# Conditioned block: Hyena/GLA mixer, RWKV mixer, two feed-forwards, final norm

A Trainium2 kernel in Tile, and a series of changes to it. Each change is traced through the code, then its result is given.

The kernel runs four sublayers over 256 tokens of width 2048, with the residual stream in the SBUF tile `self.x` and most large products built from three float32r matmuls of high and low parts. Weight blocks arrive by DMA in the pools `wp`, `wq` and `wx`, are split into `wh` and `wl`, and their products accumulate in one-bank PSUM tiles of the pools `mm` and `ps`; `residual` reads the tiles passed to it back. In `rwkv`, `self.x` is spilled to `xs` and its pool closed, and Python generators for linear streams, key lanes and pair chains are interleaved by `weave`, which fixes the code order. The outputs of the 16 pairs go to `yd`, and `rw_o` is partly accumulated from there while the last pairs are still running. Tile orders readers after writers, gives out the slots of each tag in code order and releases a tile after all its accessors.

## The inputs

The reference program's inputs, by name, type and shape:

~~~text
x: float32 [1, 256, 2048]
c: float32 [1, 2048]
mix_norm_g: float32 [1, 2048]
mix_ada_w: float32 [1, 2048, 6144]
mix_ada_b: float32 [1, 6144]
ab_w_in: float32 [1, 2048, 6176]
ab_w_out: float32 [1, 2048, 2048]
hy_conv_w: float32 [1, 3, 3072]
hy_conv_b: float32 [1, 3072]
hy_ffn_w1: float32 [1, 33, 64]
hy_ffn_b1: float32 [1, 64]
hy_freq1: float32 [1, 64]
hy_ffn_w2: float32 [1, 64, 64]
hy_ffn_b2: float32 [1, 64]
hy_freq2: float32 [1, 64]
hy_ffn_w3: float32 [1, 64, 4096]
hy_decay: float32 [1, 4096]
hy_skip: float32 [1, 2, 1024]
gla_up: float32 [1, 2, 16, 512]
gla_up_b: float32 [1, 2, 512]
gla_norm_g: float32 [1, 1024]
tm_norm_g: float32 [1, 2048]
tm_ada_w: float32 [1, 2048, 6144]
tm_ada_b: float32 [1, 6144]
rw_mu: float32 [1, 6, 2048]
rw_w_r: float32 [1, 2048, 2048]
rw_w_k: float32 [1, 2048, 2048]
rw_w_v: float32 [1, 2048, 2048]
rw_w0: float32 [1, 2, 2048]
rw_w1: float32 [1, 2, 2048, 96]
rw_w2: float32 [1, 2, 96, 2048]
rw_a0: float32 [1, 2, 2048]
rw_a1: float32 [1, 2, 2048, 96]
rw_a2: float32 [1, 2, 96, 2048]
rw_g1: float32 [1, 2048, 256]
rw_g2: float32 [1, 256, 2048]
rw_k_k: float32 [1, 2048]
rw_k_a: float32 [1, 2048]
rw_r_k: float32 [1, 32, 64]
rw_gn_g: float32 [1, 2048]
rw_gn_b: float32 [1, 2048]
rw_w_o: float32 [1, 2048, 2048]
ffn_norm_g: float32 [2, 2048]
ffn_ada_w: float32 [2, 2048, 6144]
ffn_ada_b: float32 [2, 6144]
ffn_w1: float32 [2, 2048, 8192]
ffn_w2: float32 [2, 8192, 2048]
final_norm_g: float32 [2048]
~~~

## The kernel

This version passes the check below. Parts that the changes do not touch are left out, as marked.

~~~python
import math
from contextlib import ExitStack
import numpy as np
import concourse.bass as bass
from concourse import mybir
F32 = mybir.dt.float32
F32R = mybir.dt.float32r
AF = mybir.ActivationFunctionType
ALU = mybir.AluOpType
AX = mybir.AxisListType
PSUM = bass.MemoryType.PSUM
P = 128
T = 256
D = 2048
KT = D // P
NB = 512
KG = 4
FF = 8192
EPS = 1e-6
SUBS = ("mix", "f0", "tm", "f1")
FP, FX = 1, 8
ADA = (("mix", 0), ("mix", 1), ("mix", 2), ("f0", 0), ("f0", 1), ("tm", 0), ("tm", 1), ("f0", 2), ("f1", 0), ("f1", 1), ("tm", 2), ("f1", 2))
RATE = {"mix": 5.0, "f0": 2.2, "tm": 2.0, "f1": 2.0}
HA, HB, HN, HT = 100, 100, 0, 0
BG, IV, CH, MT, B0, M0, M1, WO, LD = 6, 12, 7, 6, 2, 4, 4, 15, 4
def _weight_blocks(w):
    k, n = w.shape
    return w.reshape(k // (KG * P), KG, P, n // NB, NB).transpose(3, 0, 2, 1, 4)
def _cols(v):
    return np.asarray(v).reshape(-1, P).T
class _Pack:
    def __init__(self):
        self.parts, self.at, self.n = [], {}, 0
    def add(self, name, a):
        full = np.zeros((P, a.shape[1]), np.float32)
        full[: a.shape[0]] = a
        self.parts.append(full)
        self.at[name] = (self.n, a.shape[1])
        self.n += a.shape[1]
    def array(self):
        return np.concatenate(self.parts, axis=1)
def _hyena_constants():
# ... lines 43 to 54 left out
    g[T] = alt / (2 * T)
    tiles = lambda a: np.concatenate(np.split(a, a.shape[0] // P, axis=0), axis=1).astype(np.float32)
    tl = np.linspace(0.0, 1.0, T, dtype=np.float32)
    w = ((2.0 * math.pi / T) * np.arange(T, dtype=np.float32)).astype(np.float32)
    bands = np.linspace(1e-4, 15, 16, dtype=np.float32)
    a = (bands[:, None] * w[None, :]).astype(np.float32).astype(np.float64)
    z = np.concatenate([tl[None, :], np.cos(a), -np.sin(a)], axis=0).astype(np.float32)
    return {"F": tiles(f), "G": tiles(g), "Fim0": tiles(kim), "Fa0": tiles(kre), "zT": z, "nt": -_cols(tl)}
def _block_tri(c, strict, rev):
    i = np.arange(P)
    same = (i[:, None] // c) == (i[None, :] // c)
    d = i[None, :] - i[:, None]
    if rev:
        d = -d
    return (same & (d > 0 if strict else d >= 0)).astype(np.float32)
def _gla_constants():
    o = {}
    for d in range(2):
        m = _block_tri(64, False, d == 1)
        o[f"tri{d}"] = m / 16.0
        o[f"gm{d}"] = m
    return o
def _rwkv_constants():
    o = {}
    for d in range(2):
        st = _block_tri(64, True, d == 1)
        inc = _block_tri(64, False, d == 1)
        o[f"cum{d}"] = np.concatenate([st, inc], axis=1) * np.float32(-0.606531)
        st64, inc64 = st[:64, :64], inc[:64, :64]
# ... lines 84 to 179 left out
class Build:
    def __init__(self, ctx, tc, A, out, at, stages=None, dbg=None):
        self.ctx, self.tc, self.nc, self.A, self.out, self.at = ctx, tc, tc.nc, A, out, at
        self.stages = stages or SUBS + ("final",)
        self.dbg = dbg or {}
        self.n = 0
        self.label = "io"
    def name(self, s="t"):
        self.n += 1
        return f"{self.label}_{s}_{self.n}"
    def t(self, pool, shape, tag, bufs=None, dt=F32):
        return pool.tile(list(shape), dt, name=self.name(tag), tag=tag, bufs=bufs)
    def pool(self, ctx, name, bufs=1, **kw):
        return ctx.enter_context(self.tc.tile_pool(name=name, bufs=bufs, **kw))
    def dump(self, key, ap):
        if key in self.dbg:
            self.nc.sync.dma_start(self.dbg[key], ap)
    def run(self):
        nc, ctx, A = self.nc, self.ctx, self.A
        self.const = self.pool(ctx, "const")
        self.wp = self.pool(ctx, "wp", bufs=3)
        self.nsplit = 0
        self.due, self.rate = 0.0, 0.0
        self.pool_share = ()
        self.acc = self.pool(ctx, "acc", bufs=2)
        self.small = self.pool(ctx, "small", bufs=2)
        self.tmp = self.pool(ctx, "tmp", bufs=4)
        self.wstack = ctx.enter_context(ExitStack())
        self.open_work()
        self.mm = self.pool(ctx, "mm", bufs=4, space=PSUM)
        self.ps = self.pool(ctx, "ps", bufs=4, space=PSUM)
        npv = A["pv"].shape[1]
        self.pv = self.t(self.const, [P, npv], "pv")
        nc.sync.dma_start(self.pv, A["pv"])
        self.xstack = ctx.enter_context(ExitStack())
        self.ones = self.t(self.const, [P, P], "ones")
        nc.vector.memset(self.ones, 1.0)
        self.ones_r = self.t(self.const, [P, P], "ones_r", dt=F32R)
        nc.scalar.copy(self.ones_r, self.ones)
        self.ident = self.v("ident")
        self.s = self.t(self.const, [P, KT], "s")
        th = self.t(self.small, [P, KT], "th")
        nc.scalar.activation(th, self.v("c"), AF.Tanh, scale=0.5)
        nc.vector.tensor_scalar(th, th, 0.5, 0.5, ALU.mult, ALU.add)
        nc.vector.tensor_tensor(self.s, th, self.v("c"), ALU.mult)
        self.queue = [q for q in ADA if q[0] in self.stages]
        self.ada_done, self.ada_out, self.ahead = {}, {}, None
        self.gen = self.ada_all()
        self.ss = {}
        if self.stages[0] != "mix":
            self.load_x()
        for s in SUBS:
            if s in self.stages:
                self.label = s
                self.rate = RATE[s]
                if s[0] == "f":
                    self.ffn(s)
                elif s == "mix":
                    self.mix()
                else:
                    self.rwkv()
        self.final()
    def load_x(self):
        self.open_x(self.A["x"].rearrange("(j p) d -> p j d", p=P))
        self.ssq = self.t(self.small, [P, 2, 4], "ssq")
        for j in range(2):
            for b in range(4):
                self.square_sum(j, b)
    def open_work(self):
        self.hp = self.pool(self.wstack, self.name("hp"), bufs=4, reuse_waits="tile")
        self.ws = self.pool(self.wstack, self.name("ws"), bufs=3, reuse_waits="tile")
    def open_x(self, src):
        self.x = self.t(self.pool(self.xstack, self.name("xp"), side="right", reuse_waits="tile"), [P, 2, D], "x")
        self.nc.scalar.dma_start(self.x, src)
    def v(self, name):
        o, n = self.at[name]
        return self.pv[:, o : o + n]
    def ada_all(self):
        units = [(s, third, b, g) for s, third in self.queue for b in range(4) for g in range(KT // KG)]
        if ("mix", 1) in self.queue:
            n = 8 * KT // KG
            units[:n] = sorted(units[:n], key=lambda u: u[2])
        def load(s, third, b, g):
            w = self.t(self.wp, [P, KG, NB], "w")
            self.nc.sync.dma_start(w, self.A["ada_" + s][4 * third + b, g])
            return w
# ... lines 266 to 271 left out
    def bg(self, n=1):
        for _ in range(n):
            if self.ahead not in (None, self.label) or next(self.gen, None) is None:
                return False
        return True
    def bg_gen(self, n):
        for _ in range(n):
            if self.bg():
                yield 1
    def need(self, s, third, b=3):
        while self.ada_done.get((s, third), -1) < b:
            self.bg()
        return self.ada_out[(s, third)]
# ... lines 285 to 321 left out
    def square_sum(self, j, b):
        junk = self.t(self.tmp, [P, NB], "u")
        self.nc.scalar.activation(junk, self.x[:, j, b * NB : (b + 1) * NB], AF.Square, accum_out=self.ssq[:, j, b : b + 1])
    def rstd(self, total, n, eps, shape):
        nc = self.nc
        v = self.t(self.small, shape, "rv")
# ... lines 328 to 337 left out
    def row_rstd(self):
        nc = self.nc
        tot = self.t(self.small, [P, 2], "tot")
        nc.vector.tensor_reduce(tot, self.ssq, AX.X, ALU.add)
        return self.rstd(tot, D, EPS, [P, 2])
    def norm_t(self, s, split=True):
        h, step = self.norm_steps(s, split)
        for b in range(4):
            step(b)
        return (lambda k: [a[:, k % 8, :] for a in h[k // 8]]) if split else h
    def norm_steps(self, s, split=True):
        nc = self.nc
        r = self.row_rstd()
# ... lines 351 to 357 left out
        def step(b):
            sh, gs = self.need(s, 0, b), self.need(s, 1, b)
            for k2 in range(2 * b, 2 * b + 2):
                pt = self.t(self.ps, [P, 2, T], "ps")
                for q in range(2):
                    k = 2 * k2 + q
                    for j in range(2):
                        nc.tensor.matmul(pt[:, q, j * P : (j + 1) * P], lhsT=self.x[:, j, k * P : (k + 1) * P], rhs=dg[:, j, :], start=True, stop=True)
                if not split:
                    for q in range(2):
                        k = 2 * k2 + q
                        o = h[k // 8][:, k % 8, :]
                        if q == 0:
                            nc.scalar.activation(o, pt[:, q, :], AF.Identity, bias=sh[:, k : k + 1], scale=gs[:, k : k + 1])
                        else:
                            nc.vector.tensor_scalar(o, pt[:, q, :], gs[:, k : k + 1], sh[:, k : k + 1], ALU.mult, ALU.add)
                    continue
                u = self.t(self.tmp, [P, 2, T], "u")
                hi, lo = (a[:, 2 * k2 % 8 : 2 * k2 % 8 + 2, :] for a in h[k2 // 4])
                for q in range(2):
                    k = 2 * k2 + q
                    nc.scalar.activation(hi[:, q, :], pt[:, q, :], AF.Identity, bias=sh[:, k : k + 1], scale=gs[:, k : k + 1])
                    nc.vector.tensor_scalar(u[:, q, :], pt[:, q, :], gs[:, k : k + 1], sh[:, k : k + 1], ALU.mult, ALU.add)
                nc.gpsimd.tensor_tensor(lo, u, hi, ALU.subtract)
        return h, step
    def split(self, a, hi, lo, eng=None):
        self.nc.scalar.copy(hi, a)
        (eng or self.nc.vector).tensor_tensor(lo, a, hi, ALU.subtract)
    def parts(self, w, nj=2):
        n = w.shape[1]
        for i in range(0, n, n // 2):
            a = w[:, i : i + n // 2]
            wh, wl = [self.t(self.ws, [P, n // 2, w.shape[2]], t, dt=F32R) for t in ("wh", "wl")]
            self.nsplit += 1
            self.split(a, wh, wl, self.nc.gpsimd if self.nsplit % 8 in self.pool_share else None)
            for j in range(n // 2):
                yield i + j, wh[:, j, :], wl[:, j, :]
    def load(self, name, n, g, pools):
        p = pools[self.n % len(pools)]
        w = self.t(p, [P, KG, NB], "w")
        self.nc.sync.dma_start(w, self.A[name][n, g])
        self.due += self.rate
        while self.due >= 1.0:
            self.due -= 1.0
            self.bg()
        return w
    def prod(self, out, l, r, start, stop):
        mm = self.nc.tensor.matmul
        mm(out, lhsT=l[0], rhs=r[0], start=start, stop=False)
        mm(out, lhsT=l[0], rhs=r[1], start=False, stop=False)
        mm(out, lhsT=l[1], rhs=r[0], start=False, stop=stop)
    def feat_steps(self, name, n, act, pools):
        pt = [self.t(self.mm, [P, 2, T], "mm") for _ in range(2)]
        def step(g):
            w = self.load(name, n, g, pools)
            for j, wh, wl in self.parts(w):
                k = g * KG + j
                for q in range(4):
                    c = slice(q * P, (q + 1) * P)
                    self.prod(pt[q // 2][:, q % 2, :], (wh[:, c], wl[:, c]), act(k), k == 0 and q % 2 == 0, k == KT - 1 and q % 2 == 1)
        return pt, step
    def feat_block(self, name, n, act, pools):
        pt, step = self.feat_steps(name, n, act, pools)
        for g in range(KT // KG):
            step(g)
        return pt
    def tok_block(self, name, n, ks, act, pools, pt=None, last=True):
        first = pt is None
        pt = pt or [self.t(self.mm, [P, NB], "mm") for _ in range(2)]
        for g in range(ks[0] // KG, ks[1] // KG):
            w = self.load(name, n, g, pools)
            for j, wh, wl in self.parts(w):
                k = g * KG + j
                hi, lo = act(k)
                for m in range(2):
                    c = slice(m * P, (m + 1) * P)
                    self.prod(pt[m], (hi[:, c], lo[:, c]), (wh, wl), first and k == ks[0], last and k == ks[1] - 1)
        return pt
    def residual(self, s, n, pt, last=True):
        nc = self.nc
        gate = self.need(s, 2)
        sl = slice(n * NB, (n + 1) * NB)
        if n == 0 and last:
            self.ssq = self.t(self.small, [P, 2, 4], "ssq")
        for m in range(2):
            u = self.t(self.tmp, [P, NB], "u")
            nc.vector.tensor_tensor(u, pt[m], gate[:, sl], ALU.mult)
            nc.vector.tensor_tensor(self.x[:, m, sl], self.x[:, m, sl], u, ALU.add)
            if last:
                self.square_sum(m, n)
    def hc(self, name):
        o, n = self.at["hc"][name]
        return self.hcv[:, o : o + n]
    def sine(self, ps, b, f):
        nc = self.nc
        pool = self.tmp
        y = self.t(pool, [64, T], "u")
        nc.vector.tensor_scalar(y, ps, self.hc(b)[:64], self.hc(f)[:64], ALU.add, ALU.mult)
        n = self.t(pool, [64, T], "u")
        magic = 12582912.0
# ... lines 458 to 467 left out
    def filters(self, bp, spec):
        nc, A = self.nc, self.A
        ps = self.t(self.ps, [64, T], "ps")
        nc.tensor.matmul(ps, lhsT=self.hc("hy_w1")[:33], rhs=self.hc("zT")[:33], start=True, stop=True)
        f = self.sine(ps, "hy_ffn_b1", "hy_freq1")
        ps = self.t(self.ps, [64, T], "ps")
        nc.tensor.matmul(ps, lhsT=self.hc("hy_w2")[:64], rhs=f, start=True, stop=True)
        f = self.sine(ps, "hy_ffn_b2", "hy_freq2")
        F, Fi, Fa = self.hc("F"), self.hc("Fim0"), self.hc("Fa0")
        yield 1
# ... lines 478 to 525 left out
    def spectral(self, bp, src, k, cb):
        nc = self.nc
        F = self.hc("F")
# ... lines 529 to 548 left out
    def short_conv(self, bp, pt, n):
        nc = self.nc
        u = self.t(bp, [P, 4, T], "b")
        for q in range(4):
            c = n * 4 + q
            w = [self.v(f"cw{j}")[:, c : c + 1] for j in range(3)]
            src = pt[q // 2][:, q % 2, :]
            nc.scalar.activation(u[:, q, :], src, AF.Identity, bias=self.v("cb")[:, c : c + 1], scale=w[1])
            nc.vector.scalar_tensor_tensor(u[:, q, 1:], src[:, : T - 1], w[0], u[:, q, 1:], ALU.mult, ALU.add)
            nc.vector.scalar_tensor_tensor(u[:, q, : T - 1], src[:, 1:], w[2], u[:, q, : T - 1], ALU.mult, ALU.add)
        return u
    def to_time(self, bp, u):
        nc = self.nc
        o = self.t(bp, [P, 2, NB], "b")
        for tt in range(2):
            pt = self.t(self.ps, [P, NB], "ps")
            for q in range(4):
                nc.tensor.transpose(pt[:, q * P : (q + 1) * P], u[:, q, tt * P : (tt + 1) * P], self.ident)
            nc.scalar.copy(o[:, tt, :], pt)
        return o
    def spectrum(self, spec, o):
        while len(spec) <= o:
            next(self.fil, None)
        return spec[o]
    def hyena(self, bp, yp, spec, lhs, cb, first):
        nc = self.nc
        G = self.hc("G")
# ... lines 576 to 596 left out
    def gla(self, bp, yp, lhs):
        nc, A = self.nc, self.A
        H = 4
# ... lines 600 to 669 left out
        S = {}
# ... lines 671 to 686 left out
        G = [self.t(bp, [P, 1024], "b") for _ in range(2)]
# ... lines 688 to 727 left out
        return out
    def mix(self):
        nc = self.nc
        with ExitStack() as st:
            self.lp = self.pool(st, "lp")
            bp = self.pool(st, "bp", bufs=15, reuse_waits="tile")
            n = self.A["hc"].shape[1]
            self.hcv = self.t(self.lp, [P, n], "hc")
            nc.scalar.dma_start(self.hcv, self.A["hc"])
# ... lines 737 to 739 left out
            self.fil = self.filters(bp, spec)
            h, norm = self.norm_steps("mix")
            lhs = lambda k: [a[:, k % 8, :] for a in h[k // 8]]
            self.rate = 0.0
            sw = st.enter_context(ExitStack())
            wq = self.pool(sw, "wq")
            first = [self.feat_steps("w_in", n, lhs, [wq]) for n in (0, 2)]
            for b in range(4):
                while self.ada_done.get(("mix", 1), -1) < b:
                    next(self.fil, None)
                    self.bg(n=6)
                norm(b)
                self.bg(n=2)
                first[0][1](b)
                self.bg(n=2)
                first[1][1](b)
            self.rate = RATE["mix"]
            sw.close()
            self.xstack.close()
            yp = self.pool(st, "yp", bufs=4, reuse_waits="tile")
            y = [self.hyena(bp, yp, spec, lhs, cb, first) for cb in range(2)]
            y += self.gla(bp, yp, lhs)
            yh = [[self.t(self.hp, [P, KT // 2, T], "h", dt=F32R) for _ in range(2)] for _ in range(2)]
            for i in range(4):
                if "y" in self.dbg:
                    nc.sync.dma_start(self.dbg["y"][:, 4 * i : 4 * i + 4, :], y[i])
                for q in range(0, 4, 2):
                    c = slice(i % 2 * 4 + q, i % 2 * 4 + q + 2)
                    self.split(y[i][:, q : q + 2, :], *(a[:, c, :] for a in yh[i // 2]))
            yl = lambda k: [a[:, k % 8, :] for a in yh[k // 8]]
        self.open_x(self.A["x"].rearrange("(j p) d -> p j d", p=P))
        for n in range(4):
            pt = self.tok_block("w_out", n, (0, KT), yl, [self.wp])
            self.residual("mix", n, pt)
    def rc(self, name):
        for pack, t in self.rcv.items():
            if name in self.at[pack]:
                o, n = self.at[pack][name]
                return t[:, o : o + n]
    def pt(self, shape):
        if self.npt is not None:
            self.npt += 1
        return self.t(self.ps, shape, "ps") if self.npt is None or self.npt % 2 else self.t(self.mm, shape, "mm")
    def weave(self, *streams):
        live = [[0.0, *g] if len(g) == 3 else [0.0, *g, 0] for g in streams if g[0] is not None]
        while live:
            s = min(live, key=lambda s: (s[0] + 0.5) / s[2])
            s[0] += 1
            if s[3]:
                with self.tc.high_priority(s[3]):
                    done = next(s[1], None) is None
            else:
                done = next(s[1], None) is None
            if done:
                live.remove(s)
    def take(self, gen, n):
        for _ in range(n):
            if gen is not None and next(gen, None) is not None:
                yield 1
    def inv_sqrt(self, v, pool, tag, bufs=None):
        nc = self.nc
        r, q = (self.t(pool, list(v.shape), tag, bufs=bufs) for _ in range(2))
        nc.scalar.activation(r, v, AF.Ln)
        nc.scalar.activation(r, r, AF.Exp, scale=-0.5)
        nc.vector.scalar_tensor_tensor(q, r, -0.5, r, ALU.mult, ALU.mult)
        nc.vector.tensor_tensor(q, q, v, ALU.mult)
        return r, q
    def mixed(self, h, xx, j, k, o):
        self.nc.vector.scalar_tensor_tensor(o, xx[k // 8][:, k % 8, :], self.v(f"mu{j}")[:, k : k + 1], h[k // 8][:, k % 8, :], ALU.mult, ALU.add)
    def open_linear(self, st, bufs):
        self.ws = self.pool(st, self.name("ws"), bufs=bufs, reuse_waits="tile")
        self.xt = self.pool(st, self.name("xt"), bufs=bufs, reuse_waits="tile")
    def stream(self, name, n, src, tiles):
        nc = self.nc
        w = [self.load(name, n, 0, [self.wp])]
        def ahead(i):
            u = self.t(self.xt, [P, 2, T], "xu", bufs=2)
            nc.sync.dma_start(u, src[:, 2 * i : 2 * i + 2, :])
            x = [self.t(self.xt, [P, 2, T], t, dt=F32R) for t in ("xh", "xl")]
            self.split(u, *x, nc.gpsimd)
            if i % 2 == 1 and 2 * i + 2 < tiles:
                w.append(self.load(name, n, i // 2 + 1, [self.wp]))
            v = [self.t(self.ws, [P, 2, NB], t, dt=F32R) for t in ("wh", "wl")]
            self.split(w[i // 2][:, 2 * (i % 2) : 2 * (i % 2) + 2], *v)
            return x, v
        nxt = ahead(0)
        yield 1
        for i in range(tiles // 2):
            x, v = nxt
            if 2 * i + 2 < tiles:
                nxt = ahead(i + 1)
            for k in range(2):
                yield 2 * i + k, [a[:, k, :] for a in x], [a[:, k, :] for a in v]
    def rwkv_linear(self, name, n, j, out):
        steps = self.stream(name, n, self.xd[j], KT)
        yield next(steps)
        pt = [self.t(self.mm, [P, 2, T], "mm") for _ in range(2)]
        for k, x, w in steps:
            for q in range(4):
                c = slice(q * P, (q + 1) * P)
                self.prod(pt[q // 2][:, q % 2, :], [a[:, c] for a in w], x, k == 0 and q % 2 == 0, k == KT - 1 and q % 2 == 1)
            yield 1
        out = out()
        for q in range(2):
            self.nc.scalar.copy(out[:, 2 * q : 2 * q + 2, :], pt[q])
        yield 1
    def in_turn(self, gens, lead):
        for i, g in enumerate(gens):
            n = 18 if i == 0 else 17
            for j in range(n):
                if j == n - lead and i + 1 < len(gens):
                    next(gens[i + 1])
                next(g)
                yield 1
            next(g, None)
    def rwkv_out(self, yd, n, pt, tiles):
        steps = self.stream("rw_o", n, yd, tiles)
        yield next(steps)
        pt += [self.t(self.mm, [P, NB], "mm") for _ in range(2)]
        for k, y, w in steps:
            for m in range(2):
                self.prod(pt[m], [a[:, m * P : (m + 1) * P] for a in y], w, k == 0, False)
            yield 1
    def rwkv(self):
        nc, A, tc = self.nc, self.A, self.tc
        self.wstack.close()
        xs = tc.dram_tile([P, 2, D], F32, name="x_spill")
        self.xd = {j: tc.dram_tile([P, KT, T], F32, name=f"mix{j}") for j in (0, 2, 3)}
        yd = tc.dram_tile([P, KT, T], F32, name="y_spill")
        self.ab = [tc.dram_tile([P, 2304], F32, name=f"ab{p}") for p in range(16)]
        self.nd = [tc.dram_tile([P, 2, 1024], F32, name=f"nd{b}") for b in range(4)]
        self.rx = [tc.dram_tile([4, 32, 1024], F32, name=f"rx{b}") for b in range(4)]
        self.rt = [tc.dram_tile([4, 32, 1024], F32, name=f"rt{b}") for b in range(4)]
        self.npt = 0
        with ExitStack() as st:
            kp = self.pool(st, "kp", reuse_waits="tile")
            self.hg = self.t(kp, [P, 2, T], "hg")
            self.pc = self.t(kp, [P, 16, 2, 4], "pc")
            self.ksc = self.t(kp, [P, 2, KT], "ksc")
            nc.vector.tensor_scalar(self.ksc[:, 0, :], self.v("ka"), 0.5, None, ALU.mult)
            nc.vector.tensor_scalar(self.ksc[:, 1, :], self.v("ka"), -0.5, 1.0, ALU.mult, ALU.add)
            vp = self.pool(st, "vp", reuse_waits="tile")
            vt = {}
            def values(n, pool):
                def tiles():
                    vt[n] = self.t(pool, [P, 4, T], "v")
                    return vt[n]
                yield from self.rwkv_linear("rw_v", n, 3, tiles)
            st1 = st.enter_context(ExitStack())
            self.open_linear(st1, 3)
            rk = self.pool(st1, "rk", reuse_waits="tile")
            self.rcv = {}
            for n, pool in (("rc", kp), ("rc1", rk)):
                self.rcv[n] = self.t(pool, [P, A[n].shape[1]], n)
                nc.scalar.dma_start(self.rcv[n], A[n])
            self.hw = self.t(rk, [97, 2, T], "hw")
            self.ha = self.t(rk, [97, 2, T], "ha")
            kr = {}
            def keys(n):
                k, r = (self.t(rk, [P, 4, T], t, bufs=2) for t in ("k", "r"))
                kr[n] = [r, k]
                yield from self.rwkv_linear("rw_k", n, 2, lambda: k)
                kr[n] += self.norm_keys(rk, n, k)
            mains = [g for n in range(4) for g in (keys(n), self.rwkv_linear("rw_r", n, 0, lambda n=n: kr[n][0]))]
            mains = self.in_turn(mains + [values(0, vp)], LD)
            with ExitStack() as st2:
                self.hp = self.pool(st2, "hp", bufs=4, reuse_waits="tile")
                h = self.norm_t("tm", False)
                nc.scalar.dma_start(xs, self.x)
                self.xstack.close()
                xx = [self.t(self.hp, [P, 8, T], "h") for _ in range(2)]
                for i in range(2):
                    a, o = h[i], xx[i]
                    nc.gpsimd.tensor_tensor(o[:, :, 1 : T - 1], a[:, :, : T - 2], a[:, :, 2:], ALU.add)
                    nc.gpsimd.tensor_copy(o[:, :, 0], a[:, :, 1])
                    nc.gpsimd.tensor_copy(o[:, :, T - 1], a[:, :, T - 2])
                    nc.vector.scalar_tensor_tensor(o, o, 0.5, a, ALU.mult, ALU.subtract)
                self.rate = 0.0
                mixes = self.spill_mixes(h, xx)
                for _ in range(8):
                    next(mixes)
                self.weave((self.lora(h, xx), 16), (mixes, 16), (self.take(mains, 35), 35))
            self.ep = self.pool(st, "ep", side="right", reuse_waits="tile")
            with st1:
                p1 = self.pool(st1, "p1", reuse_waits="tile")
                for n in range(4):
                    r, k, kk, kh = kr[n]
                    up = [None, None]
                    def lane(o):
                        for i in range(2):
                            p = 4 * n + 2 * i + o
                            if o == 0:
                                up[i] = self.t(p1, [97, 4, T], "up", bufs=2)
                                nc.sync.dma_start(up[i], A["rw_up"][p // 2])
                            c = p % 4
                            yield from self.rwkv_keys(p1, p, r[:, c, :], k[:, c, :], kk[:, c, :], kh[:, c, :], up[i][:, :, o * P : (o + 1) * P])
                    def late():
                        for _ in range(3):
                            yield 1
                        yield from lane(1)
                    self.weave((self.take(mains, 34), 34 if n < 3 else 17), (lane(0), 21), (late(), 24), (self.invert(n - 1) if n else None, 34))
            with ExitStack() as st1:
                self.open_linear(st1, 2)
                p2 = self.pool(st1, "p2", reuse_waits="tile")
                tc.keep_in_program_order(nc.scalar.preload_act_table_set("natural_log_exp_and_others"))
                inv = self.invert(3)
                Z = [self.pair_load(p2, p) for p in range(2)]
                main = values(1, p2)
                for _ in self.take(main, M0):
                    pass
                self.weave((self.pair_prep(p2, Z[0], vt[0][:, 0, :]), 12), (self.take(main, M1), M1))
                chains, pt0, pt1 = {}, [], []
                for p in range(18):
                    if p in (3, 7):
                        main = values(p // 4 + 2, (vp, p2)[p // 4 % 2])
                        next(main)
                    if p == WO - 1:
                        main = self.rwkv_out(yd, 0, pt0, 14)
                        next(main)
                    if p < 16:
                        chains[p] = self.pair_chain(p2, Z[p])
                    nx = None
                    if p < 15:
                        nx = self.pair_prep(p2, Z[p + 1], vt[(p + 1) // 4][:, (p + 1) % 4, :])
                    if p < 14:
                        Z.append(self.pair_load(p2, p + 2))
                    if p == 17:
                        self.npt = None
                        other = self.rwkv_out(yd, 1, pt1, 14)
                    self.weave(
                        (other, 15) if p == 17 else (None, 1),
                        (chains[p - 1], 6, HB) if 0 < p < 17 else (None, 1),
                        (self.take(chains[p], CH), CH, HA) if p < 16 else (None, 1),
                        (nx, 12, HN),
                        (self.pair_tail(p2, Z[p - 2], yd) if p > 1 else None, 8, HT),
                        (self.take(main, MT), MT) if main is not None and p not in (3, 7, WO - 1) else (None, 1),
                        (self.take(inv, IV), IV) if p * IV < 34 else (self.bg_gen(BG), BG) if p >= B0 else (None, 1),
                    )
        self.open_x(xs)
        self.open_work()
        yh = [[self.t(self.hp, [P, 8, T], "h", dt=F32R) for _ in range(2)] for _ in range(2)]
        for k in range(0, KT, 2):
            u = self.t(self.tmp, [P, 2, T], "u")
            nc.scalar.dma_start(u, yd[:, k : k + 2, :])
            self.split(u, *(a[:, k % 8 : k % 8 + 2, :] for a in yh[k // 8]))
            if "y" in self.dbg:
                nc.sync.dma_start(self.dbg["y"][:, k : k + 2, :], u)
        yl = lambda k: [a[:, k % 8, :] for a in yh[k // 8]]
        for n, pt in enumerate((pt0, pt1)):
            w = self.load("rw_o", n, 3, [self.wp])
            v = [self.t(self.ws, [P, 2, NB], t, dt=F32R) for t in ("wh", "wl")]
            self.split(w[:, 2:], *v)
            for k in (14, 15):
                for m in range(2):
                    self.prod(pt[m], [a[:, m * P : (m + 1) * P] for a in yl(k)], [a[:, k - 14, :] for a in v], False, k == 15)
            self.residual("tm", n, pt)
        for n in (2, 3):
            self.residual("tm", n, self.tok_block("rw_o", n, (0, KT), yl, [self.wp]))
    def spill_mixes(self, h, xx):
        for j in (2, 0, 3):
            for k in range(0, KT, 2):
                u = self.t(self.tmp, [P, 2, T], "u")
                for q in range(2):
                    self.mixed(h, xx, j, k + q, u[:, q, :])
                self.nc.sync.dma_start(self.xd[j][:, k : k + 2, :], u)
                yield 1
    def lora(self, h, xx):
        nc, A = self.nc, self.A
        acc = [self.t(self.ps, [P, 2, T], "ps") for _ in range(3)]
        for k in range(KT):
            if k % 2 == 0:
                w = self.t(self.wp, [P, 2, 640], "w")
                nc.sync.dma_start(w, A["rw_lo"][k // 2])
            for n, j in enumerate((1, 4, 5)):
                m = 96 if n < 2 else P
                z = self.t(self.tmp, [P, T], "u")
                self.mixed(h, xx, j, k, z)
                for d in range(2):
                    c0 = n * 192 + d * m
                    nc.tensor.matmul(acc[n][:m, d, :], lhsT=w[:, k % 2, c0 : c0 + m], rhs=z, start=k == 0 and d == 0, stop=k == KT - 1 and d == 1)
            yield 1
        hw, ha, hg = self.hw, self.ha, self.hg
# ... lines 1022 to 1027 left out
    def norm_keys(self, rp, n, k):
        nc = self.nc
        V = nc.vector
        col = lambda i: self.v("kk")[:, 4 * n + i : 4 * n + i + 1]
        ss = self.t(rp, [P, 4, T], "kk", bufs=2)
        for q in range(2):
            sq = self.t(self.tmp, [P, 2, T], "u")
            for i in range(2):
                nc.scalar.activation(sq[:, i, :], k[:, 2 * q + i, :], AF.Square, scale=col(2 * q + i))
            pt = self.pt([P, 2, T])
            nc.tensor.matmul(pt, lhsT=self.rc("bo"), rhs=sq, start=True, stop=True)
            V.tensor_scalar(ss[:, 2 * q : 2 * q + 2, :], pt, 1e-24, None, ALU.max)
        r, q = self.inv_sqrt(ss, rp, "rn", 4)
        V.scalar_tensor_tensor(r, q, 1.5, r, ALU.add, ALU.mult)
        for i in range(4):
            V.scalar_tensor_tensor(ss[:, i, :], k[:, i, :], col(i), r[:, i, :], ALU.mult, ALU.mult)
        nc.gpsimd.tensor_scalar(q, ss, 0.5, None, ALU.mult)
        return ss, q
    def rwkv_keys(self, rp, p, r, k, kk, kh, up):
        nc, A = self.nc, self.A
        V, Gp, S, PE = nc.vector, nc.gpsimd, nc.scalar, nc.tensor
        top, bot = slice(0, 64), slice(64, 128)
        c4 = lambda ap: ap.rearrange("p (c t) -> p c t", t=64)
        b, pb = p // 4, p % 4
        scs = []
        kr = self.t(rp, [P, T], "kr", bufs=2)
        Gp.tensor_tensor(kr, k, r, ALU.mult)
        S.activation(kr, kr, AF.Copy, scale=self.v("rw_r_k")[:, p : p + 1])
        for d in range(2):
# ... lines 1057 to 1141 left out
    def pair_load(self, rp, p):
        nc = self.nc
        b, pb = p // 4, p % 4
        z = {"p": p}
        z["ar"] = ar = self.t(rp, [P, 2, 2, T], "ar", bufs=2)
        z["bk"] = bk = self.t(rp, [P, 2, 4, P], "bk", bufs=2)
        ab = self.ab[p][:, :2048].rearrange("p (d n) -> p d n", d=2)
        nc.sync.dma_start(bk.rearrange("p d c n -> p d (c n)"), ab[:, :, 512:])
        nc.sync.dma_start(ar.rearrange("p d a t -> p d (a t)"), ab[:, :, :512])
        z["N"] = N = self.t(rp, [P, 2, 4, 64], "N", bufs=2)
        nc.sync.dma_start(N.rearrange("p d n j -> p d (n j)"), self.nd[b][:, :, 256 * pb : 256 * pb + 256])
        z["X"] = X = self.t(rp, [P, 8, 64], "X", bufs=4)
        z["T"] = Tt = self.t(rp, [P, 4, 32], "T", bufs=2)
        nc.gpsimd.memset(X, 0.0)
        for quad in range(4):
            rows, h = slice(32 * quad, 32 * quad + 32), quad % 2
            o = 32768 * quad + 8192 * pb
            rx, rt = self.rx[b], self.rt[b]
            nc.sync.dma_start(X[rows, :, 32 * h : 32 * h + 32], bass.AP(tensor=rx.tensor, offset=rx.offset + o, ap=[[32, 32], [1024, 8], [1, 32]]))
            nc.sync.dma_start(Tt[rows], bass.AP(tensor=rt.tensor, offset=rt.offset + o + 4096 * h, ap=[[32, 32], [1024, 4], [1, 32]]))
        return z
    def pair_prep(self, rp, z, v):
# ... lines 1164 to 1175 left out
        for d in range(2):
            Q = self.t(rp, [P, 4, 2, 64], "Q", bufs=6)
# ... lines 1178 to 1229 left out
    def pair_chain(self, rp, z):
# ... lines 1231 to 1282 left out
        for d in range(2):
# ... lines 1284 to 1296 left out
            yield 1
    def pair_tail(self, rp, z, yd):
        nc = self.nc
        V, Gp, S, PE = nc.vector, nc.gpsimd, nc.scalar, nc.tensor
        p, o, bon = z["p"], z["o"], z["bon"]
        col = lambda n: self.v(n)[:, p : p + 1]
        pt = self.pt([P, T])
        PE.matmul(pt, lhsT=self.rc("bo"), rhs=o, start=True, stop=True)
        Gp.tensor_tensor(bon, bon, z["v"], ALU.mult)
        yield 1
        V.scalar_tensor_tensor(o, pt, -1.0 / 64.0, o, ALU.mult, ALU.add)
        sq = self.t(rp, [P, T], "gn", bufs=4)
        S.activation(sq, o, AF.Square)
        yield 1
        pt = self.pt([P, T])
        PE.matmul(pt, lhsT=self.rc("bo"), rhs=sq, start=True, stop=True)
        yield 1
        va = self.t(rp, [P, T], "gn", bufs=4)
        V.tensor_scalar(va, pt, 1.0 / 64.0, 64e-5, ALU.mult, ALU.add)
        rs, q = self.inv_sqrt(va, rp, "gn", 4)
        yield 1
        V.scalar_tensor_tensor(rs, q, 1.5, rs, ALU.add, ALU.mult)
        V.tensor_tensor(o, o, rs, ALU.mult)
        S.activation(o, o, AF.Identity, scale=col("rw_gn_g"), bias=col("rw_gn_b"))
        yield 1
        Gp.tensor_tensor(o, o, bon, ALU.add)
        pt = self.pt([P, T])
        for j in range(2):
            PE.matmul(pt, lhsT=z["g2"][:, j, :], rhs=self.hg[:, j, :], start=j == 0, stop=j == 1)
        yield 1
        V.tensor_tensor(o, o, pt, ALU.mult)
        nc.sync.dma_start(yd[:, p, :], o)
    def ffn(self, s):
        nc = self.nc
        l = int(s[1])
        with ExitStack() as st:
            hid_p = self.pool(st, "hid", bufs=8, reuse_waits="tile")
            wx = self.pool(st, "wx", bufs=2, reuse_waits="tile")
            pools = [self.wp, wx]
            h = self.norm_t(s)
            for half in range(2):
                hid = []
                for n in range(8):
                    if n % 2 == 0:
                        hid.append([self.t(hid_p, [P, 8, T], "hid", dt=F32R) for _ in range(2)])
                    pt = self.feat_block(f"w1_{l}", 8 * half + n, h, pools)
                    for q in range(2):
                        u = self.t(self.tmp, [P, 2, T], "u")
                        nc.scalar.activation(u, pt[q], AF.Relu)
                        nc.vector.tensor_tensor(u, u, u, ALU.mult)
                        c = slice((n % 2) * 4 + 2 * q, (n % 2) * 4 + 2 * q + 2)
                        self.split(u, *(a[:, c, :] for a in hid[-1]), nc.gpsimd)
                act = lambda k: [a[:, k % 8, :] for a in hid[k // 8 - 4 * half]]
                for n in range(D // NB):
                    pt = self.tok_block(f"w2_{l}", n, (32 * half, 32 * half + 32), act, pools)
                    self.residual(s, n, pt, half == 1)
    def final(self):
        self.label = "fin"
        nc = self.nc
        if "final" not in self.stages:
            nc.sync.dma_start(self.out.rearrange("(j p) d -> p j d", p=P), self.x)
            return
        r = self.row_rstd()
# ... lines 1360 to 1362 left out
        for j in range(2):
            for b in range(4):
                sl = slice(b * NB, (b + 1) * NB)
                nc.vector.scalar_tensor_tensor(self.x[:, j, sl], self.x[:, j, sl], r[:, j : j + 1], fg[:, sl], ALU.mult, ALU.mult)
            nc.sync.dma_start(ov[:, j, :], self.x[:, j, :])
def kernel(**inputs):
    import concourse.bacc as bacc
    import concourse.tile as tile
    from concourse.bass_utils import run_bass_kernel_spmd
    arrays, at = layout(inputs)
    nc = bacc.Bacc("TRN2", target_bir_lowering=False, num_devices=1)
    A = {n: nc.dram_tensor(f"in_{n}", a.shape, mybir.dt.from_np(a.dtype), kind="ExternalInput").ap() for n, a in arrays.items()}
    out = nc.dram_tensor("out", (T, D), F32, kind="ExternalOutput").ap()
    with tile.TileContext(nc) as tc, ExitStack() as ctx:
        Build(ctx, tc, A, out, at).run()
    r = run_bass_kernel_spmd(nc, [{f"in_{n}": a for n, a in arrays.items()}], core_ids=[0])
    return r.results[0]["out"].reshape(1, T, D)
~~~

## The check

Each version is built for the chip and then run in the instruction-level simulator with its race detector on. The run must end, and the outputs must be finite and agree with the reference within bounds. A version can fail by a data race (a PSUM bank conflict among them), a semaphore race, a deadlock, NaN or inf, wrong values, a read of memory that it has not written, or a refusal by the build. The simulator fills memory that was never written with NaN and refuses most reads of bytes that still belong to an earlier tile. Tile gives a tile its slot at its first write; tiles of one tag take their slots in the order in which the code first writes them, while other ready work may be reordered; a deadlock over slots is found when the kernel is built.

## Change 1, to the kernel above

~~~diff
--- before.py
+++ after.py
@@ -21,7 +21,6 @@
 FP, FX = 1, 8
 ADA = (("mix", 0), ("mix", 1), ("mix", 2), ("f0", 0), ("f0", 1), ("tm", 0), ("tm", 1), ("f0", 2), ("f1", 0), ("f1", 1), ("tm", 2), ("f1", 2))
 RATE = {"mix": 5.0, "f0": 2.2, "tm": 2.0, "f1": 2.0}
-HA, HB, HN, HT = 100, 100, 0, 0
 BG, IV, CH, MT, B0, M0, M1, WO, LD = 6, 12, 7, 6, 2, 4, 4, 15, 4
 def _weight_blocks(w):
     k, n = w.shape
@@ -777,20 +776,14 @@
                 o, n = self.at[pack][name]
                 return t[:, o : o + n]
     def pt(self, shape):
-        if self.npt is not None:
-            self.npt += 1
-        return self.t(self.ps, shape, "ps") if self.npt is None or self.npt % 2 else self.t(self.mm, shape, "mm")
+        self.npt += 1
+        return self.t(self.ps, shape, "ps") if self.npt % 2 else self.t(self.mm, shape, "mm")
     def weave(self, *streams):
-        live = [[0.0, *g] if len(g) == 3 else [0.0, *g, 0] for g in streams if g[0] is not None]
+        live = [[0.0, g, n] for g, n in streams if g is not None]
         while live:
             s = min(live, key=lambda s: (s[0] + 0.5) / s[2])
             s[0] += 1
-            if s[3]:
-                with self.tc.high_priority(s[3]):
-                    done = next(s[1], None) is None
-            else:
-                done = next(s[1], None) is None
-            if done:
+            if next(s[1], None) is None:
                 live.remove(s)
     def take(self, gen, n):
         for _ in range(n):
@@ -823,7 +816,7 @@
             self.split(w[i // 2][:, 2 * (i % 2) : 2 * (i % 2) + 2], *v)
             return x, v
         nxt = ahead(0)
-        yield 1
+        yield None
         for i in range(tiles // 2):
             x, v = nxt
             if 2 * i + 2 < tiles:
@@ -852,8 +845,8 @@
                 next(g)
                 yield 1
             next(g, None)
-    def rwkv_out(self, yd, n, pt, tiles):
-        steps = self.stream("rw_o", n, yd, tiles)
+    def rwkv_out(self, yd, pt, tiles):
+        steps = self.stream("rw_o", 0, yd, tiles)
         yield next(steps)
         pt += [self.t(self.mm, [P, NB], "mm") for _ in range(2)]
         for k, y, w in steps:
@@ -894,13 +887,12 @@
                 nc.scalar.dma_start(self.rcv[n], A[n])
             self.hw = self.t(rk, [97, 2, T], "hw")
             self.ha = self.t(rk, [97, 2, T], "ha")
-            kr = {}
             def keys(n):
                 k, r = (self.t(rk, [P, 4, T], t, bufs=2) for t in ("k", "r"))
-                kr[n] = [r, k]
+                keys.out = r, k
                 yield from self.rwkv_linear("rw_k", n, 2, lambda: k)
-                kr[n] += self.norm_keys(rk, n, k)
-            mains = [g for n in range(4) for g in (keys(n), self.rwkv_linear("rw_r", n, 0, lambda n=n: kr[n][0]))]
+                keys.norm = self.norm_keys(rk, n, k)
+            mains = [g for n in range(4) for g in (keys(n), self.rwkv_linear("rw_r", n, 0, lambda: keys.out[0]))]
             mains = self.in_turn(mains + [values(0, vp)], LD)
             with ExitStack() as st2:
                 self.hp = self.pool(st2, "hp", bufs=4, reuse_waits="tile")
@@ -923,7 +915,7 @@
             with st1:
                 p1 = self.pool(st1, "p1", reuse_waits="tile")
                 for n in range(4):
-                    r, k, kk, kh = kr[n]
+                    (r, k), (kk, kh) = keys.out, keys.norm
                     up = [None, None]
                     def lane(o):
                         for i in range(2):
@@ -948,13 +940,13 @@
                 for _ in self.take(main, M0):
                     pass
                 self.weave((self.pair_prep(p2, Z[0], vt[0][:, 0, :]), 12), (self.take(main, M1), M1))
-                chains, pt0, pt1 = {}, [], []
+                chains, pt0 = {}, []
                 for p in range(18):
                     if p in (3, 7):
                         main = values(p // 4 + 2, (vp, p2)[p // 4 % 2])
                         next(main)
                     if p == WO - 1:
-                        main = self.rwkv_out(yd, 0, pt0, 14)
+                        main = self.rwkv_out(yd, pt0, 12)
                         next(main)
                     if p < 16:
                         chains[p] = self.pair_chain(p2, Z[p])
@@ -963,15 +955,11 @@
                         nx = self.pair_prep(p2, Z[p + 1], vt[(p + 1) // 4][:, (p + 1) % 4, :])
                     if p < 14:
                         Z.append(self.pair_load(p2, p + 2))
-                    if p == 17:
-                        self.npt = None
-                        other = self.rwkv_out(yd, 1, pt1, 14)
                     self.weave(
-                        (other, 15) if p == 17 else (None, 1),
-                        (chains[p - 1], 6, HB) if 0 < p < 17 else (None, 1),
-                        (self.take(chains[p], CH), CH, HA) if p < 16 else (None, 1),
-                        (nx, 12, HN),
-                        (self.pair_tail(p2, Z[p - 2], yd) if p > 1 else None, 8, HT),
+                        (chains[p - 1], 6) if 0 < p < 17 else (None, 1),
+                        (self.take(chains[p], CH), CH) if p < 16 else (None, 1),
+                        (nx, 12),
+                        (self.pair_tail(p2, Z[p - 2], yd) if p > 1 else None, 8),
                         (self.take(main, MT), MT) if main is not None and p not in (3, 7, WO - 1) else (None, 1),
                         (self.take(inv, IV), IV) if p * IV < 34 else (self.bg_gen(BG), BG) if p >= B0 else (None, 1),
                     )
@@ -985,16 +973,12 @@
             if "y" in self.dbg:
                 nc.sync.dma_start(self.dbg["y"][:, k : k + 2, :], u)
         yl = lambda k: [a[:, k % 8, :] for a in yh[k // 8]]
-        for n, pt in enumerate((pt0, pt1)):
-            w = self.load("rw_o", n, 3, [self.wp])
-            v = [self.t(self.ws, [P, 2, NB], t, dt=F32R) for t in ("wh", "wl")]
-            self.split(w[:, 2:], *v)
-            for k in (14, 15):
-                for m in range(2):
-                    self.prod(pt[m], [a[:, m * P : (m + 1) * P] for a in yl(k)], [a[:, k - 14, :] for a in v], False, k == 15)
-            self.residual("tm", n, pt)
+        block = lambda n, ks, **kw: self.tok_block("rw_o", n, ks, yl, [self.wp], **kw)
+        pt1 = block(1, (0, 12), last=False)
+        self.residual("tm", 0, block(0, (12, KT), pt=pt0))
+        self.residual("tm", 1, block(1, (12, KT), pt=pt1))
         for n in (2, 3):
-            self.residual("tm", n, self.tok_block("rw_o", n, (0, KT), yl, [self.wp]))
+            self.residual("tm", n, block(n, (0, KT)))
     def spill_mixes(self, h, xx):
         for j in (2, 0, 3):
             for k in range(0, KT, 2):
~~~

The change drops `high_priority` from `weave`, keeps key tiles in `keys.out` and `keys.norm` instead of `kr[n]`, and has `rwkv_out` build only `pt0` over 12 tiles. Two things are to be checked: whether `keys.out` names block `n`'s tiles whenever block `n`'s `rw_r` stream and lanes read it, and whether `pt0` and `pt1` each sum all `KT` tiles once in one accumulation group.

`in_turn` runs `keys(0)` for 18 steps and block 0's `rw_r` stream for 17. With `LD` = 4 it calls `next(gens[i + 1])` at `j` = 13 of those 17, which starts `keys(1)` and executes `keys.out = r, k` for block 1. The `rw_r` stream calls `out()` at `j` = 16, so block 0's result is copied into block 1's `r`. `take(mains, 35)` ends there, as 18 + 17 = 35, and the loop at `n` = 0 unpacks block 1's `r` and `k` beside block 0's `kk` and `kh`.

Block 1's `k` is first written by `self.nc.scalar.copy` in the 17th step of `take(mains, 34)`. `weave` starts `lane(0)` at its third pick, and `rwkv_keys` begins with `Gp.tensor_tensor(kr, k, r, ALU.mult)`.

`pt0` takes tiles 0 to 11 in six steps each at `p` = 15 and 16, then 12 to 15 with the stop; `pt1` starts at 0 and stops at 15. Both groups are whole. The read of the unwritten `k` meets bytes of an earlier tile.

Verdict: it reads memory that it has not written, or goes out of bounds.

Result: the version read memory that it had not written, or went out of bounds.

~~~text
RuntimeError: Attempt to read data for sbuf tensor tm_k_1927_12824 (id: 1665) accessed memory that's potentially conflicting with
  - f0_hid_1312_8591 (line 190, 
~~~

## Change 2, to the kernel above

~~~diff
--- before.py
+++ after.py
@@ -975,7 +975,16 @@
                         (self.take(main, MT), MT) if main is not None and p not in (3, 7, WO - 1) else (None, 1),
                         (self.take(inv, IV), IV) if p * IV < 34 else (self.bg_gen(BG), BG) if p >= B0 else (None, 1),
                     )
-        self.open_x(xs)
+                y = [self.t(self.xt, [P, 2, T], t, dt=F32R) for t in ("xh", "xl")]
+                for i in range(2):
+                    self.split(Z[14 + i]["o"], *(a[:, i, :] for a in y))
+                for n, pt in enumerate((pt0, pt1)):
+                    w = self.load("rw_o", n, 3, [self.wp])
+                    v = [self.t(self.ws, [P, 2, NB], t, dt=F32R) for t in ("wh", "wl")]
+                    self.split(w[:, 2:], *v)
+                    for i in range(2):
+                        for m in range(2):
+                            self.prod(pt[m], [a[:, i, m * P : (m + 1) * P] for a in y], [a[:, i, :] for a in v], False, i == 1)
         self.open_work()
         yh = [[self.t(self.hp, [P, 8, T], "h", dt=F32R) for _ in range(2)] for _ in range(2)]
         for k in range(0, KT, 2):
~~~

The change multiplies `Z[14]["o"]` and `Z[15]["o"]` into `pt0` and `pt1` before the `p2` pool closes, and removes `self.open_x(xs)` after it. Two things are to be checked: whether `self.x` is a live tile holding the `xs` data when `residual("tm", ...)` uses it, and whether tiles 14 and 15 of `rw_o` enter `pt0` and `pt1` exactly once.

`self.xstack.close()` stands before the lanes, and `rwkv` no longer assigns `self.x` afterwards. `residual` therefore accesses the old tile, and Tile releases a tile only after all its accessors. `self.ep`, opened next on the same `side="right"`, lies on those bytes, so its tiles wait for that release. The residuals need `pt0` and `pt1`, which need the block work using `ep`, in lines left out.

The key lanes, whose pool `p1` reaches into the old tile's bytes too, hold back the `mm` tiles that `pt` deals them. Tiles of `mm` are first written in code order, so a woven `rwkv_linear` behind them cannot begin its products. Its first three `ahead` calls fill the 3 `xh` and 3 `wh` slots; the fourth and fifth hold both `xu` slots and the sixth waits. `w[1]`, half split, with `w[2]` and `w[3]` holds all 3 slots of `w`, and the next stream's `load` waits. The circle is closed.

`rwkv_out` covers tiles 0 to 13, the new lines add 14 and 15, and `for k in (14, 15)` adds them again. Those wrong sums are never reached, because the build stops on the deadlock.

Verdict: it deadlocks.

Result: the version deadlocked.

~~~text
DeadlockException: Deadlock detected!
Tile tm_w_2147_13828 (needed by I-13829, InstDMACopy from kernel.py::398) is waiting for a slot of tag 'w' of pool 'wp' (bufs=3); all of that tag's slots are held by tm_w_2059_13431, tm_w_2090_13558, tm_w_2112_13676.
Tile tm_xh_2088_13554 (needed by I-13556, InstTensorCopy from kernel.py::384) is waiting for a slot of tag 'xh' of pool 'tm_xt_1730' (bufs=3); all of that tag's slots are held by tm_xh_2035_13315, tm_xh_2057_13427, tm_xh_2072_13491.
Tile tm_wh_2091_13560 (needed by I-13562, InstTensorCopy from kernel.py::384) is waiting for a slot of tag 'wh' of pool 'tm_ws_1729' (bufs=3); all of that tag's slots are held by tm_wh_2037_13319, tm_wh_2060_13433, tm_wh_2074_13495.
[cut]
~~~

## Change 3, to the kernel above

~~~diff
--- before.py
+++ after.py
@@ -20,8 +20,8 @@
 SUBS = ("mix", "f0", "tm", "f1")
 FP, FX = 1, 8
 ADA = (("mix", 0), ("mix", 1), ("mix", 2), ("f0", 0), ("f0", 1), ("tm", 0), ("tm", 1), ("f0", 2), ("f1", 0), ("f1", 1), ("tm", 2), ("f1", 2))
-RATE = {"mix": 5.0, "f0": 2.2, "tm": 2.0, "f1": 2.0}
-HA, HB, HN, HT = 100, 100, 0, 0
+RATE = {"mix": 4.0, "f0": 3.3, "tm": 2.0, "f1": 2.0}
+HA, HB, HN, HT = 1000, 1000, 0, 0
 BG, IV, CH, MT, B0, M0, M1, WO, LD = 6, 12, 7, 6, 2, 4, 4, 15, 4
 def _weight_blocks(w):
     k, n = w.shape
@@ -975,26 +975,31 @@
                         (self.take(main, MT), MT) if main is not None and p not in (3, 7, WO - 1) else (None, 1),
                         (self.take(inv, IV), IV) if p * IV < 34 else (self.bg_gen(BG), BG) if p >= B0 else (None, 1),
                     )
-        self.open_x(xs)
+                y = [self.t(self.xt, [P, 2, T], t, dt=F32R) for t in ("xh", "xl")]
+                for i in range(2):
+                    self.split(Z[14 + i]["o"], *(a[:, i, :] for a in y))
+                for n, pt in enumerate((pt0, pt1)):
+                    w = self.load("rw_o", n, 3, [self.wp])
+                    v = [self.t(self.ws, [P, 2, NB], t, dt=F32R) for t in ("wh", "wl")]
+                    self.split(w[:, 2:], *v)
+                    for i in range(2):
+                        for m in range(2):
+                            self.prod(pt[m], [a[:, i, m * P : (m + 1) * P] for a in y], [a[:, i, :] for a in v], False, i == 1)
         self.open_work()
         yh = [[self.t(self.hp, [P, 8, T], "h", dt=F32R) for _ in range(2)] for _ in range(2)]
         for k in range(0, KT, 2):
             u = self.t(self.tmp, [P, 2, T], "u")
-            nc.scalar.dma_start(u, yd[:, k : k + 2, :])
+            nc.sync.dma_start(u, yd[:, k : k + 2, :])
             self.split(u, *(a[:, k % 8 : k % 8 + 2, :] for a in yh[k // 8]))
-            if "y" in self.dbg:
-                nc.sync.dma_start(self.dbg["y"][:, k : k + 2, :], u)
+        if "y" in self.dbg:
+            nc.sync.dma_start(self.dbg["y"], yd)
+        self.open_x(xs)
+        for n, pt in enumerate((pt0, pt1)):
+            self.residual("tm", n, pt)
         yl = lambda k: [a[:, k % 8, :] for a in yh[k // 8]]
-        for n, pt in enumerate((pt0, pt1)):
-            w = self.load("rw_o", n, 3, [self.wp])
-            v = [self.t(self.ws, [P, 2, NB], t, dt=F32R) for t in ("wh", "wl")]
-            self.split(w[:, 2:], *v)
-            for k in (14, 15):
-                for m in range(2):
-                    self.prod(pt[m], [a[:, m * P : (m + 1) * P] for a in yl(k)], [a[:, k - 14, :] for a in v], False, k == 15)
-            self.residual("tm", n, pt)
-        for n in (2, 3):
-            self.residual("tm", n, self.tok_block("rw_o", n, (0, KT), yl, [self.wp]))
+        for n, pool in ((2, self.ps), (3, self.mm)):
+            pt = [self.t(pool, [P, NB], "ps" if n == 2 else "mm") for _ in range(2)]
+            self.residual("tm", n, self.tok_block("rw_o", n, (0, KT), yl, [self.wp], pt))
     def spill_mixes(self, h, xx):
         for j in (2, 0, 3):
             for k in range(0, KT, 2):
~~~

The change retunes `RATE`, `HA` and `HB`, finishes `pt0` and `pt1` from `Z[14]["o"]` and `Z[15]["o"]` inside the `p2` scope, and passes `tok_block` preallocated PSUM tiles for blocks 2 and 3. Two things are to be checked: whether `Z[14 + i]["o"]` holds its final value when `split` reads it, and whether the first product into each passed `pt` tile starts its accumulation group.

`pair_tail` for pair 14 runs at `p` = 16 and for pair 15 at `p` = 17. `weave` drops a stream only when it is exhausted, so `V.tensor_tensor(o, o, pt, ALU.mult)`, after the sixth `yield`, is traced before `split`, and Tile orders the read after that write. The value is final. `RATE`, `HA` and `HB` change only when work is issued.

`tok_block` still computes `first = pt is None`. For `n` = 2 the caller passes two new `ps` tiles, so `first` is False, and `first and k == ks[0]` is False at `k` = 0. All 48 matmuls into each tile thus run without a start.

The bank last held an earlier `ps` tile, whose matmuls set its written bits. The Trainium skill, "PSUM — Partial Sum Buffer", says that a matmul without `first_mm` adds where the bit is set. The first product for `m` = 0 therefore reads the earlier tile's bytes, which the simulator refuses; a chip would add the stale sums. Block 3 has the same fault in `mm`, but block 2 comes first.

Verdict: it reads memory that it has not written, or goes out of bounds.

Result: the version read memory that it had not written, or went out of bounds.

~~~text
RuntimeError: Attempt to read data for psum tensor tm_ps_4421_23601 (id: 1079) accessed memory that's potentially conflicting with
  - tm_ps_4331_23224 (line 191, 
~~~

## Change 4, to the kernel above

This one passes the check and is taken as given; later changes start from it.

~~~diff
--- before.py
+++ after.py
@@ -20,8 +20,8 @@
 SUBS = ("mix", "f0", "tm", "f1")
 FP, FX = 1, 8
 ADA = (("mix", 0), ("mix", 1), ("mix", 2), ("f0", 0), ("f0", 1), ("tm", 0), ("tm", 1), ("f0", 2), ("f1", 0), ("f1", 1), ("tm", 2), ("f1", 2))
-RATE = {"mix": 5.0, "f0": 2.2, "tm": 2.0, "f1": 2.0}
-HA, HB, HN, HT = 100, 100, 0, 0
+RATE = {"mix": 4.0, "f0": 3.3, "tm": 2.0, "f1": 2.0}
+HA, HB, HN, HT = 1000, 1000, 0, 0
 BG, IV, CH, MT, B0, M0, M1, WO, LD = 6, 12, 7, 6, 2, 4, 4, 15, 4
 def _weight_blocks(w):
     k, n = w.shape
@@ -421,8 +421,7 @@
         for g in range(KT // KG):
             step(g)
         return pt
-    def tok_block(self, name, n, ks, act, pools, pt=None, last=True):
-        first = pt is None
+    def tok_block(self, name, n, ks, act, pools, pt=None):
         pt = pt or [self.t(self.mm, [P, NB], "mm") for _ in range(2)]
         for g in range(ks[0] // KG, ks[1] // KG):
             w = self.load(name, n, g, pools)
@@ -431,7 +430,7 @@
                 hi, lo = act(k)
                 for m in range(2):
                     c = slice(m * P, (m + 1) * P)
-                    self.prod(pt[m], (hi[:, c], lo[:, c]), (wh, wl), first and k == ks[0], last and k == ks[1] - 1)
+                    self.prod(pt[m], (hi[:, c], lo[:, c]), (wh, wl), k == ks[0], k == ks[1] - 1)
         return pt
     def residual(self, s, n, pt, last=True):
         nc = self.nc
@@ -975,26 +974,31 @@
                         (self.take(main, MT), MT) if main is not None and p not in (3, 7, WO - 1) else (None, 1),
                         (self.take(inv, IV), IV) if p * IV < 34 else (self.bg_gen(BG), BG) if p >= B0 else (None, 1),
                     )
-        self.open_x(xs)
+                y = [self.t(self.xt, [P, 2, T], t, dt=F32R) for t in ("xh", "xl")]
+                for i in range(2):
+                    self.split(Z[14 + i]["o"], *(a[:, i, :] for a in y))
+                for n, pt in enumerate((pt0, pt1)):
+                    w = self.load("rw_o", n, 3, [self.wp])
+                    v = [self.t(self.ws, [P, 2, NB], t, dt=F32R) for t in ("wh", "wl")]
+                    self.split(w[:, 2:], *v)
+                    for i in range(2):
+                        for m in range(2):
+                            self.prod(pt[m], [a[:, i, m * P : (m + 1) * P] for a in y], [a[:, i, :] for a in v], False, i == 1)
         self.open_work()
         yh = [[self.t(self.hp, [P, 8, T], "h", dt=F32R) for _ in range(2)] for _ in range(2)]
         for k in range(0, KT, 2):
             u = self.t(self.tmp, [P, 2, T], "u")
-            nc.scalar.dma_start(u, yd[:, k : k + 2, :])
+            nc.sync.dma_start(u, yd[:, k : k + 2, :])
             self.split(u, *(a[:, k % 8 : k % 8 + 2, :] for a in yh[k // 8]))
-            if "y" in self.dbg:
-                nc.sync.dma_start(self.dbg["y"][:, k : k + 2, :], u)
+        if "y" in self.dbg:
+            nc.sync.dma_start(self.dbg["y"], yd)
+        self.open_x(xs)
+        for n, pt in enumerate((pt0, pt1)):
+            self.residual("tm", n, pt)
         yl = lambda k: [a[:, k % 8, :] for a in yh[k // 8]]
-        for n, pt in enumerate((pt0, pt1)):
-            w = self.load("rw_o", n, 3, [self.wp])
-            v = [self.t(self.ws, [P, 2, NB], t, dt=F32R) for t in ("wh", "wl")]
-            self.split(w[:, 2:], *v)
-            for k in (14, 15):
-                for m in range(2):
-                    self.prod(pt[m], [a[:, m * P : (m + 1) * P] for a in yl(k)], [a[:, k - 14, :] for a in v], False, k == 15)
-            self.residual("tm", n, pt)
-        for n in (2, 3):
-            self.residual("tm", n, self.tok_block("rw_o", n, (0, KT), yl, [self.wp]))
+        for n, pool in ((2, self.ps), (3, self.mm)):
+            pt = [self.t(pool, [P, NB], "ps" if n == 2 else "mm") for _ in range(2)]
+            self.residual("tm", n, self.tok_block("rw_o", n, (0, KT), yl, [self.wp], pt))
     def spill_mixes(self, h, xx):
         for j in (2, 0, 3):
             for k in range(0, KT, 2):
~~~

## Change 5, on top of change 4

~~~diff
--- before.py
+++ after.py
@@ -988,17 +988,21 @@
         yh = [[self.t(self.hp, [P, 8, T], "h", dt=F32R) for _ in range(2)] for _ in range(2)]
         for k in range(0, KT, 2):
             u = self.t(self.tmp, [P, 2, T], "u")
-            nc.sync.dma_start(u, yd[:, k : k + 2, :])
+            nc.scalar.dma_start(u, yd[:, k : k + 2, :])
             self.split(u, *(a[:, k % 8 : k % 8 + 2, :] for a in yh[k // 8]))
-        if "y" in self.dbg:
-            nc.sync.dma_start(self.dbg["y"], yd)
-        self.open_x(xs)
+            if "y" in self.dbg:
+                nc.sync.dma_start(self.dbg["y"][:, k : k + 2, :], u)
+        yl = lambda k: [a[:, k % 8, :] for a in yh[k // 8]]
         for n, pt in enumerate((pt0, pt1)):
+            w = self.load("rw_o", n, 3, [self.wp])
+            v = [self.t(self.ws, [P, 2, NB], t, dt=F32R) for t in ("wh", "wl")]
+            self.split(w[:, 2:], *v)
+            for k in (14, 15):
+                for m in range(2):
+                    self.prod(pt[m], [a[:, m * P : (m + 1) * P] for a in yl(k)], [a[:, k - 14, :] for a in v], False, k == 15)
             self.residual("tm", n, pt)
-        yl = lambda k: [a[:, k % 8, :] for a in yh[k // 8]]
-        for n, pool in ((2, self.ps), (3, self.mm)):
-            pt = [self.t(pool, [P, NB], "ps" if n == 2 else "mm") for _ in range(2)]
-            self.residual("tm", n, self.tok_block("rw_o", n, (0, KT), yl, [self.wp], pt))
+        for n in (2, 3):
+            self.residual("tm", n, self.tok_block("rw_o", n, (0, KT), yl, [self.wp]))
     def spill_mixes(self, h, xx):
         for j in (2, 0, 3):
             for k in range(0, KT, 2):
@@ -1377,7 +1381,7 @@
     nc = bacc.Bacc("TRN2", target_bir_lowering=False, num_devices=1)
     A = {n: nc.dram_tensor(f"in_{n}", a.shape, mybir.dt.from_np(a.dtype), kind="ExternalInput").ap() for n, a in arrays.items()}
     out = nc.dram_tensor("out", (T, D), F32, kind="ExternalOutput").ap()
-    with tile.TileContext(nc) as tc, ExitStack() as ctx:
+    with tile.TileContext(nc, schedule_with_timeline_sim=True) as tc, ExitStack() as ctx:
         Build(ctx, tc, A, out, at).run()
     r = run_bass_kernel_spmd(nc, [{f"in_{n}": a for n, a in arrays.items()}], core_ids=[0])
     return r.results[0]["out"].reshape(1, T, D)
~~~

The change puts the tile-14 and tile-15 products after the `yd` reload, removes `self.open_x(xs)` and the preallocated `pt` tiles, and sets `schedule_with_timeline_sim=True`. Two things are to be checked: whether `pt0` and `pt1` receive tiles 14 and 15 exactly once, given the products inside the `p2` scope, and whether `self.x` is a live tile holding `xs` when `residual` uses it.

`rwkv_out` adds tiles 0 to 13 to `pt0` and `pt1`. The lines inside the `p2` scope, which the diff keeps, add `Z[14]["o"]` and `Z[15]["o"]` with the stop at `i == 1`, and the new `for k in (14, 15)` loop adds the same two tiles from `yl(k)` without a start. Both tiles are summed twice. The build has to end before that can show.

`self.xstack.close()` ends the pool of `self.x` before the lanes, and with `self.open_x(xs)` gone `residual` accesses that old tile. Its release follows all accessors. `self.ep` lies on its bytes with `side="right"`, so the block work using `ep`, in lines left out, waits for the residuals, which wait for that work through `pt0` and `pt1`.

The `mm` tiles dealt to the key lanes, whose pool `p1` reaches into the old tile's bytes too, come earlier in code than a woven stream's, so the stream's products cannot begin. Three `ahead` calls fill `xh` and `wh` (3 each), two more fill `xu` (2), and `w[1]` to `w[3]` fill `w` (3). The next `load` waits; `schedule_with_timeline_sim=True` only orders ready work, and none is left.

Verdict: it deadlocks.

Result: the version deadlocked.

~~~text
DeadlockException: Deadlock detected!
Tile tm_w_2147_13828 (needed by I-13829, InstDMACopy from kernel.py::398) is waiting for a slot of tag 'w' of pool 'wp' (bufs=3); all of that tag's slots are held by tm_w_2059_13431, tm_w_2090_13558, tm_w_2112_13676.
Tile tm_wh_2091_13560 (needed by I-13562, InstTensorCopy from kernel.py::384) is waiting for a slot of tag 'wh' of pool 'tm_ws_1729' (bufs=3); all of that tag's slots are held by tm_wh_2037_13319, tm_wh_2060_13433, tm_wh_2074_13495.
Tile tm_xu_2109_13670 (needed by I-13671, InstDMACopy from kernel.py::816) is waiting for a slot of tag 'xu' of pool 'tm_xt_1730' (bufs=2); all of that tag's slots are held by tm_xu_2087_13552, tm_xu_2101_13621.
[cut]
~~~

## Change 6, on top of change 4

~~~diff
--- before.py
+++ after.py
@@ -784,12 +784,7 @@
         while live:
             s = min(live, key=lambda s: (s[0] + 0.5) / s[2])
             s[0] += 1
-            if s[3]:
-                with self.tc.high_priority(s[3]):
-                    done = next(s[1], None) is None
-            else:
-                done = next(s[1], None) is None
-            if done:
+            if next(s[1], None) is None:
                 live.remove(s)
     def take(self, gen, n):
         for _ in range(n):
@@ -1377,7 +1372,7 @@
     nc = bacc.Bacc("TRN2", target_bir_lowering=False, num_devices=1)
     A = {n: nc.dram_tensor(f"in_{n}", a.shape, mybir.dt.from_np(a.dtype), kind="ExternalInput").ap() for n, a in arrays.items()}
     out = nc.dram_tensor("out", (T, D), F32, kind="ExternalOutput").ap()
-    with tile.TileContext(nc) as tc, ExitStack() as ctx:
+    with tile.TileContext(nc, schedule_with_timeline_sim=True) as tc, ExitStack() as ctx:
         Build(ctx, tc, A, out, at).run()
     r = run_bass_kernel_spmd(nc, [{f"in_{n}": a for n, a in arrays.items()}], core_ids=[0])
     return r.results[0]["out"].reshape(1, T, D)
~~~

The change makes `weave` advance every stream without `high_priority` and builds the kernel with `schedule_with_timeline_sim=True`. Two things are to be checked: whether every slot wait among the tiles of the woven streams can be met in the order the new schedule gives, and whether the reads of `rx`, `rt` and `yd` stay ordered after the DMAs that write them.

`weave` picks by `(s[0] + 0.5) / s[2]` and never read `s[3]` for the choice, so the streams advance in the same code order with the same tiles. Slots of a tag are taken in that order: `xh` has 3 slots, then 2 in the `p2` scope, and `X` has 4. Only the next tile of a tag can take a free slot, and a release needs only the accessors to finish. An instruction that is ready therefore stays ready whatever is issued before it. The set of instructions that can be issued does not depend on the order chosen, and the version it starts from issues them all.

`rx`, `rt` and `yd` are `tc.dram_tile` tiles, so Tile records their writers and readers in code order. `pair_tail` writes `yd` tile 13 at `p` = 15; `ahead(6)` of `main` reads it at `p` = 16 and `other` at `p` = 17. The Trainium skill, "DMA: Bandwidth & Descriptors", says to wait for the first DMA's full completion increment before issuing a DMA that reads what it wrote; Tile generates that wait from the dependency, independent of priority or schedule.

Verdict: it passes the check.

Result: the version passed the check.
